# A change to a kernel

A Trainium2 kernel in raw Bass. Each change is traced through the code before it is run; then its result is given, and at the end why.

## The inputs

From the reference program:

~~~python
D_MODEL = 2048
BATCH = 1
SEQ = 256
DEPTH = 1
DEC_BATCH = 8
DEC_SEQ = 8
PAST_LEN = 2048
PAGE_SIZE = 128
D_MIX = 2 * D_MODEL
D_SSM = D_MIX // 2
D_CONV = D_MIX - D_SSM
SSD_HEAD_DIM = 64
SSD_HEADS = D_SSM // SSD_HEAD_DIM
SSD_GROUPS = 4
SSD_REP = SSD_HEADS // SSD_GROUPS
SSD_STATE = 128
SSD_CONV_W = 4
SSD_CHUNK = 128
D_XBC = D_SSM + 2 * SSD_GROUPS * SSD_STATE
CONF_CONV_W = 31
D_FF = 4 * D_MODEL
Z_END = D_SSM
XBC_END = Z_END + D_XBC
DT_END = XBC_END + SSD_HEADS
N_IN = DT_END + 2 * D_CONV
EPS = 1e-6
kernel_name = "hymba_ssd_conformer_sandwich_decoder_step"
_drawn_inputs = setup_inputs
def setup_inputs(seed: int = 0) -> dict:
    key = jax.random.key(seed)
    ks = jax.random.split(key, 24)
    nrm = lambda k, s, sc: jax.random.normal(k, s, jnp.float32) * sc
    dt0 = jnp.exp(jax.random.uniform(ks[8], (DEPTH, SSD_HEADS), jnp.float32) * (math.log(0.1) - math.log(0.001)) + math.log(0.001))
    dt_bias = dt0 + jnp.log(-jnp.expm1(-dt0))
    a_log = jnp.log(jax.random.uniform(ks[9], (DEPTH, SSD_HEADS), jnp.float32, 1.0, 16.0))
    return {
        "x_prompt": nrm(ks[0], (BATCH, SEQ, D_MODEL), 1.0),
        "x_sample": nrm(ks[1], (DEC_BATCH, DEC_SEQ, D_MODEL), 1.0),
        "state_ssm": nrm(ks[2], (DEPTH, DEC_BATCH, SSD_HEADS, SSD_HEAD_DIM, SSD_STATE), 0.3),
        "state_ssd_conv": nrm(ks[3], (DEPTH, DEC_BATCH, SSD_CONV_W - 1, D_XBC), 1.0),
        "state_conformer_conv": nrm(ks[4], (DEPTH, DEC_BATCH, CONF_CONV_W - 1, D_CONV), 0.5),
        "w_in": nrm(ks[5], (DEPTH, D_MODEL, N_IN), D_MODEL ** -0.5),
        "ssd_conv_w": nrm(ks[6], (DEPTH, SSD_CONV_W, D_XBC), SSD_CONV_W ** -0.5),
        "ssd_conv_b": nrm(ks[7], (DEPTH, D_XBC), 0.02),
        "dt_bias": dt_bias,
        "a_log": a_log,
        "d_skip": 1.0 + nrm(ks[10], (DEPTH, SSD_HEADS), 0.1),
        "ssd_norm_w": 1.0 + nrm(ks[11], (DEPTH, D_SSM), 0.05),
        "conf_conv_w": nrm(ks[12], (DEPTH, CONF_CONV_W, D_CONV), CONF_CONV_W ** -0.5),
        "conf_conv_b": nrm(ks[13], (DEPTH, D_CONV), 0.02),
        "conf_norm_w": 1.0 + nrm(ks[14], (DEPTH, D_CONV), 0.05),
        "conf_norm_b": nrm(ks[15], (DEPTH, D_CONV), 0.02),
        "w_out": nrm(ks[16], (DEPTH, D_MIX, D_MODEL), D_MIX ** -0.5),
        "norm_pre_mix": 1.0 + nrm(ks[17], (DEPTH, D_MODEL), 0.05),
        "norm_post_mix": 1.0 + nrm(ks[18], (DEPTH, D_MODEL), 0.05),
        "norm_pre_mlp": 1.0 + nrm(ks[19], (DEPTH, D_MODEL), 0.05),
        "norm_post_mlp": 1.0 + nrm(ks[20], (DEPTH, D_MODEL), 0.05),
        "w_up": nrm(ks[21], (DEPTH, D_MODEL, D_FF), D_MODEL ** -0.5),
        "w_down": nrm(ks[22], (DEPTH, D_FF, D_MODEL), D_FF ** -0.5),
    }
def setup_inputs(seed=0):
    import zlib
    import numpy as np
    out = dict(_drawn_inputs(seed))
    spreads = {}
    factors = {'conf_conv_b': 3.335, 'conf_norm_b': 6.93}
    for name, (base, spread) in spreads.items():
        noise = np.random.default_rng([zlib.crc32(name.encode()), seed]).standard_normal(out[name].shape)
        drawn = base * np.exp(spread * noise) if base else spread * noise
        out[name] = __import__('jax').numpy.asarray(drawn.astype(out[name].dtype))
    for name, factor in factors.items():
        out[name] = (out[name] * factor).astype(out[name].dtype)
    return out
~~~

## The kernel

This version passes the check below. Parts that the changes do not touch are left out, as marked.

~~~python
from contextlib import ExitStack
import numpy as np
import concourse.bass as bass
from concourse import mybir
F32 = mybir.dt.float32
F32R = mybir.dt.float32r
BF16 = mybir.dt.bfloat16
ALU = mybir.AluOpType
ACT = mybir.ActivationFunctionType
ds = bass.ds
P = 128
D = 2048
NT = D // P
SEQ = 256
NB, DS = 8, 8
TOK = SEQ + NB * DS
HEADS, HD, GROUPS, STATE = 32, 64, 4, 128
D_XBC = D + 2 * GROUPS * STATE
NX = D_XBC // P
TAPS, XTAPS = 31, 4
HALO, XHALO = TAPS - 1, XTAPS - 1
# ... lines 22 to 27 left out
VLEN = PEXT + NB * SEXT
# ... lines 29 to 33 left out
R_CONV, R_CB, R_NW, R_NB, R_SSD, R_PREMIX, R_POSTMIX, R_PREMLP, R_POSTMLP, R_XW, R_XB, R_DSKIP = (
    1, 32, 33, 34, 35, 36, 37, 38, 39, 40, 44, 0)
NROW = 45
Q_DT, Q_GLU, Q_XBC, Q_Z, Q_WC, Q_WS, Q_MLP = 0, 1, 17, 29, 37, 45, 53
# ... lines 38 to 42 left out
class Steps:
    def __init__(self, sem):
        self.sem, self.at, self.made = sem, 0, 0
    def inc(self, ins):
        ins.then_inc(self.sem, 1)
        self.at = self.at + 1
        self.made += 1
        return self.at
    def enter(self, i, first, per):
        self.top, self.per, self.first = self.at, per, first
        self.at = (i - first) * per + self.top
        self.made = 0
    def leave(self, turns):
        assert self.made == self.per, (self.made, self.per)
        self.at = self.top + turns * self.per
def build(nc, x_prompt, x_sample, state_ssm, state_ssd_conv, state_conf, w_in, ssd_conv_w, ssd_conv_b,
# ... lines 59 to 61 left out
    with ExitStack() as ctx:
        def sem(name):
            return ctx.enter_context(nc.semaphore(name))
        slab = ctx.enter_context(nc.sbuf_tensor("slab", [P, 53200], F32, align_bytes=64))
        base = (int(nc.sbuf_base) - 53200 * 4)
        cursor = [0]
        def place(name, shape, dt=F32, at=None):
            size = int(np.prod(shape[1:])) * (2 if dt == BF16 else 4)
            size = -(-size // 32) * 8
            off = cursor[0] if at is None else at
            if at is None:
                cursor[0] += size
            assert off + size <= 53200, (name, off, size)
            return nc.alloc_sbuf_tensor_at(name, shape, dt, offset=base + 4 * off)
# ... lines 76 to 78 left out
        raw = place("raw", [P, 4, 4, 256])
        whi = place("whi", [P, 4, 4, 256], F32R)
        wlo = place("wlo", [P, 4, 4, 256], F32R)
        ar = cursor[0]
        cursor[0] += 22240
        vx = place("vx", [P, NT, VLEN], at=ar)
        xb = place("xb", [P, NX, TOK], at=ar + NT * VLEN)
# ... lines 86 to 89 left out
        sst = place("sst", [NB * XHALO, D_XBC], at=ar + 15360)
# ... lines 91 to 109 left out
        par = place("par", [P, NT, NROW])
        sw = place("sw", [P, NX, XTAPS + 1])
        ident = place("ident", [P, P])
# ... lines 113 to 125 left out
        sm = cursor[0]
        xs = place("xs", [P, NX, NB * XHALO])
        xe = place("xe", [P, 2, 2, XLEN])
        vst = place("vst", [P, 2, VNEW])
# ... lines 130 to 142 stand in the diff
        hb = place("hb", [HEADS, 3, TOK], BF16, at=ar + 18432 + 9 * TOK)
        wgt = place("wgt", [P, 2, TOK], at=sm)
        h0 = place("h0", [P, 2, NB, P], at=sm + 640)
        hout = place("hout", [P, NB, P], at=sm + 2688)
        ecb = place("ecb", [P, 192], at=sm + 3712)
# ... lines 148 to 151 left out
        sq2 = place("sq2", [P, 2, TOK], at=sm)
        acc2 = place("acc2", [P, 2, TOK], at=sm + 640)
        rh = place("rh", [P, 2, TOK], at=sm + 1280)
        hs = place("hs", [P, 2, TOK], at=sm + 1920)
        t4 = place("t4", [P, 4, TOK], at=sm + 2560)
# ... lines 157 to 166 stand in the diff
        par_in, cst_in, sst_in, dcol_in = sem("par_in"), sem("cst_in"), sem("sst_in"), sem("dcol_in")
        consts = sem("consts")
        x_trans, x_copied, t1_done = sem("x_trans"), sem("x_copied"), sem("t1_done")
        par_trans, par_done = sem("par_trans"), sem("par_done")
        rms_root, diag_done, rb_mm, rb_done = sem("rms_root"), sem("diag_done"), sem("rb_mm"), sem("rb_done")
        cst_trans, cst_done, sst_trans, sst_done = (
            sem("cst_trans"), sem("cst_done"), sem("sst_trans"), sem("sst_done"))
        xt_stored, halo_zero = sem("xt_stored"), sem("halo_zero")
# ... lines 175 to 181 stand in the diff
            sem("mean_mm"), sem("mean_done"), sem("cent_done"), sem("sq_ready"), sem("sq_used"),
            sem("var_root"), sem("cn_done"), sem("silu_done"))
        bt_ready, bt_trans, btok_ready, bm_ready, cb_done = (
            sem("bt_ready"), sem("bt_trans"), sem("btok_ready"), sem("bm_ready"), sem("cb_done"))
        xst_ready, xtile_trans, xd_ready, seg_done, exp_done, mixw_done = (
            sem("xst_ready"), sem("xtile_trans"), sem("xd_ready"), sem("seg_done"), sem("exp_done"),
            sem("mixw_done"))
        h0_in = [sem("h0_in0"), sem("h0_in1")]
        h0_trans, h0t_ready, pstart_done, hts_ready = (
            sem("h0_trans"), sem("h0t_ready"), sem("pstart_done"), sem("hts_ready"))
        selt_ready = sem("selt_ready")
        ecb_mm, ecb_ready, st_done, hnew_done, pst_done, y_done, y_read, g_done = (
            sem("ecb_mm"), sem("ecb_ready"), sem("st_done"), sem("hnew_done"), sem("pst_done"),
            sem("y_done"), sem("y_read"), sem("g_done"))
        hout_out, pst_out = sem("hout_out"), sem("pst_out")
        gss_done, gn_mm, gn_root, gn_done = sem("gss_done"), sem("gn_mm"), sem("gn_root"), sem("gn_done")
        xr_in, acc_done, rms_mm, root2, rb2_done, t4_done, x1_done = (
            sem("xr_in"), sem("acc_done"), sem("rms_mm"), sem("root2"), sem("rb2_done"), sem("t4_done"),
            sem("x1_done"))
        rh_done, hs_done, hhi_done, hid_ready = sem("rh_done"), sem("hs_done"), sem("hhi_done"), sem("hid_ready")
        ot_trans, ot_copied, y_out, old_rows = sem("ot_trans"), sem("ot_copied"), sem("y_out"), sem("old_rows")
# ... lines 203 to 211 left out
        def v_sample1(t, lo, hi):
            return vx[:, t, PEXT:VLEN].rearrange("p (b j) -> p b j", b=NB)[:, :, lo:hi]
        def seqs(ap):
            return ap.rearrange("p (b j) -> p b j", b=NB)
# ... lines 216 to 218 left out
        @block.sync
        def _(sp):
            for c in range(2):
# ... lines 222 to 231 stand in the diff
            def body(mat, pair0, cols, i):
                for p in range(2):
                    for kq in range(4):
                        load(mat[:, 4 * kq:4 * kq + 4, ds(cols[p] , 256)], pair0 + 2 * i + p, kq)
            with sp.Fori(0, 8) as i:
# ... lines 237 to 254 left out
        def _(pool):
            st = Steps(pool_step)
            pool.dma_start(prow[R_CONV:R_CONV + TAPS, :], conf_conv_w[0]).then_inc(par_in, 16)
# ... lines 258 to 261 left out
            pool.dma_start(prow[R_XW:R_XW + XTAPS, :], ssd_conv_w[0, :, 0:D]).then_inc(par_in, 16)
            pool.dma_start(prow[R_XB:R_XB + 1, :], ssd_conv_b[:, 0:D]).then_inc(par_in, 16)
            pool.dma_start(dsk[:], d_skip).then_inc(dsk_in, 16)
            pool.dma_start(prow2[0:XTAPS, :], ssd_conv_w[0, :, D:D_XBC]).then_inc(par_in, 16)
            pool.dma_start(prow2[XTAPS:XTAPS + 1, :], ssd_conv_b[:, D:D_XBC]).then_inc(par_in, 16)
# ... lines 267 to 303 left out
            pool.affine_select(out=blk[:], in_=blk[:], compare_op=ALU.is_ge, fill=0.0, base=64 + DS - 1,
                               pattern=[[DS, NB]], channel_multiplier=-1).then_inc(consts, 1)
# ... lines 306 to 308 left out
            pool.dma_start(sst[:], state_ssd_conv[0].rearrange("b j d -> (b j) d")).then_inc(sst_in, 16)
            pool.dma_start(dcol[:, 0:1], dt_bias.rearrange("o h -> h o")).then_inc(dcol_in, 16)
            pool.dma_start(dcol[:, 1:2], a_log.rearrange("o h -> h o")).then_inc(dcol_in, 16)
            pool.dma_start(s_cc[0, :, 0:HALO - DS, :], state_conf[0, :, DS:HALO, :]).then_inc(old_rows, 16)
# ... lines 313 to 316 left out
            pool.memset(vx[:, :, 0:HALO], 0.0).then_inc(halo_zero, 1)
            def plain():
                pool.sem_inc(pool_turn, 1)
            def gather_v(i):
                pool.wait_ge(read_dve, i + 1)
                if not (isinstance(i, int) and i == 0):
                    pool.wait_ge(vt_done, i)
                plain()
                pool.tensor_copy(vst[:, :, 0:HALO], v_prompt(2 * i, 2, SEQ, PEXT))
                for n in range(2):
                    last = pool.tensor_copy(seqs(vst[:, n, HALO:VNEW]), v_sample1(2 * i + n, HALO, SEXT))
                last.then_inc(vst_ready, 1)
            def store_v(i):
                pool.wait_ge(vtok_ready, i + 1)
                pool.dma_start(p_cc[0, 0, :, ds(256 * i, 256)], vtok[0:HALO, :]).then_inc(vout, 16)
                pool.dma_start(s_cc[0, :, HALO - DS:HALO, ds(256 * i, 256)], vtok[HALO:VNEW, :]
                               ).then_inc(vout, 16)
            def sum_tile(j):
                pool.wait_ge(conv_turn, j + 2)
                pool.wait_ge(pool_step, st.at)
                plain()
# ... lines 338 to 351 stand in the diff
                    pool.wait_ge(xwt_done, i)
                plain()
                pool.tensor_copy(xw[:, p, :, 0:XHALO], xe[:, p, :, XPEXT - XHALO:XPEXT])
                for n in range(2):
                    last = pool.tensor_copy(
                        seqs(xw[:, p, n, XHALO:XNEW]), seqs(xe[:, p, n, XPEXT:XLEN])[:, :, XSEXT - XHALO:XSEXT])
                last.then_inc(xw_ready, 1)
            def store_x(i):
                pool.wait_ge(xtok_ready, i + 1)
# ... lines 361 to 381 stand in the diff
                g = zg[:, 4 * i + j, :]
                if j == 0:
                    st.inc(pool.tensor_tensor(gss[:, i, :], g, g, ALU.mult))
                    return
                v = st.inc(pool.tensor_tensor(sqp[:], g, g, ALU.mult))
# ... lines 387 to 400 left out
            pool.sem_inc(gss_done, 1)
# ... lines 402 to 415 left out
            with pool.Fori(0, 8) as r:
                st.enter(r, 0, 2)
                pool.wait_ge(read_dve, 8 + r + 1)
                square_pair(2 * r)
                st.leave(8)
            pool.sem_inc(acc_done, 1)
# ... lines 422 to 428 left out
            pool.sem_inc(acc_done, 1)
# ... lines 430 to 433 left out
            for r in range(8):
                pool.wait_ge(read_dve, 32 + r + 1)
# ... lines 436 to 440 left out
            pool.sem_inc(acc_done, 1)
# ... lines 442 to 445 left out
        def _(act):
            st = Steps(act_step)
            def split(pair, kq, width=256):
                act.wait_ge(raw_ready[kq], 16 * (pair + 1))
                if not (isinstance(pair, int) and pair == 0):
                    act.wait_ge(weights_used, 4 * pair + kq - 3)
                act.activation(whi[:, kq, :, 0:width], raw[:, kq, :, 0:width], ACT.Copy).then_inc(hi_done, 1)
            def ahead(pair0, i, c):
                split(pair0 + 2 * i + (c + 2) // 4, (c + 2) % 4)
# ... lines 455 to 471 left out
            act.activation(sw[:, 0:NT, :], par[:, :, R_XW:R_XB + 1], ACT.Copy).then_inc(par_done, 1)
            act.wait_ge(rb_mm, 1)
            act.activation(rb[:], ps[:, 4, 0:TOK], ACT.Copy).then_inc(rb_done, 1)
# ... lines 475 to 477 left out
            for t in range(NT):
                act.wait_ge(x_trans, t + 1)
                act.activation(xt0[:, t, :], ps[:, t % 4, 0:TOK], ACT.Copy).then_inc(x_copied, 1)
# ... lines 481 to 485 left out
            split(Q_DT, 2, P)
            split(Q_DT, 3, P)
            split(Q_GLU, 0)
# ... lines 489 to 503 stand in the diff
                    act.wait_ge(dcol_in, 32)
                    act.activation(hw[:, 0, :], ps[0:HEADS, 4, 0:TOK], ACT.Identity, bias=dcol[:, 0:1]
# ... lines 506 to 518 left out
            def sigmoid(i):
                act.wait_ge(weights_used, 4 * (Q_GLU + 2 * i) + 4)
                if not (isinstance(i, int) and i == 0):
                    act.wait_ge(read_dve, i)
                act.activation(sg[:], gemm_bank(0), ACT.Sigmoid).then_inc(read_act, 1)
            def v_rows(i):
                act.wait_ge(vt_done, i + 1)
# ... lines 526 to 540 stand in the diff
                        v_rows(i - 1)
            glu(0)
            with act.Fori(1, 8) as i:
                glu(i)
            def xbc_evac(i, p):
                r = 2 * i + p
                act.wait_ge(weights_used, 4 * (Q_XBC + r) + 4)
                if not (isinstance(i, int) and i == 0):
                    act.wait_ge(xconv_done, r - 1)
                    act.wait_ge(xw_ready, r - 1)
                buf = xe[:, p, :, XPEXT:XLEN].rearrange("p n (b j) -> p n b j", b=NB)
# ... lines 552 to 562 stand in the diff
                act.wait_ge(xwt_done, i + 1)
                if not (isinstance(i, int) and i == 0):
                    act.wait_ge(xout, 32 * i)
                act.activation(xtok[:], ps[0:XNEW, 5, :], ACT.Copy).then_inc(xtok_ready, 1)
            def xbc(i):
# ... lines 568 to 573 stand in the diff
                        xbc_evac(i, 0)
                    if c == 5:
                        xbc_silu(i, 0)
                        if first:
                            v_rows(7)
                        else:
# ... lines 580 to 586 stand in the diff
            def z_silu(i, p):
                act.wait_ge(weights_used, 4 * (Q_Z + 2 * i + p) + 4)
                act.activation(zg[:, ds(4 * i + 2 * p, 2), :], gemm_bank(p), ACT.Silu).then_inc(read_act, 1)
# ... lines 590 to 595 stand in the diff
                        x_rows(5)
                    if c == 3:
                        z_silu(i, 0)
                    if c == 7:
                        z_silu(i, 1)
# ... lines 601 to 611 left out
            for c in range(8):
                ahead(Q_Z, 3, c)
                if c == 1:
                    act.wait_ge(mean_mm, 1)
                    act.activation(rb[:], ps[:, 4, 0:TOK], ACT.Copy, scale=1.0 / D).then_inc(mean_done, 1)
# ... lines 617 to 623 left out
            act.activation(rb[:], ps[:, 4, 0:TOK], ACT.Sqrt, bias=eps[:, 0:1], scale=1.0 / D).then_inc(var_root, 1)
# ... lines 625 to 630 left out
            def conf_hi(t):
                act.wait_ge(silu_done, t + 1)
                if t == 0:
                    act.wait_ge(weights_used, 4 * Q_WC)
                act.activation(ahi[:, t, 0:SEQ], vx[:, t, 0:SEQ], ACT.Copy)
                act.activation(seqs(ahi[:, t, SEQ:TOK]), v_sample1(t, 0, DS), ACT.Copy).then_inc(ahi_done, 1)
# ... lines 637 to 641 left out
            def stage_x(T):
                if not (isinstance(T, int) and T == 0):
                    act.wait_ge(xtile_trans, T)
                act.activation(xst[:], xb[:, T, :], ACT.Copy).then_inc(xst_ready, 1)
            def stage_b(i):
                if not (isinstance(i, int) and i == 0):
                    act.wait_ge(cb_done, i)
                act.activation(bt[:], xb[:, NT + i, :], ACT.Copy).then_inc(bt_ready, 1)
# ... lines 650 to 659 left out
            def wc(i, final=False):
                for j in range(4):
                    T = 4 * i + j
                    first = isinstance(i, int) and i == 0 and j == 0
# ... lines 664 to 724 left out
            act.activation(rb[:], ps[:, 4, 0:TOK], ACT.Sqrt, bias=eps[:, 0:1], scale=1.0 / D).then_inc(root2, 1)
# ... lines 726 to 731 left out
            def up(q, i, start=False):
                for c in range(8):
# ... lines 734 to 738 left out
                    if c % 4 == 3:
# ... lines 740 to 744 left out
                        act.activation(hhi[:, ds(4 * i + 2 * p, 2), :], hs[:], ACT.Copy).then_inc(hhi_done, 1)
            def down(q, i, last=False):
                for c in range(8):
                    if not (last and c >= 6):
                        ahead(q_down(q), i, c)
                    if c % 4 == 3 and isinstance(q, int) and q == 0:
                        p = c // 4
                        act.wait_ge(weights_used, 4 * (q_down(q) + 2 * i + p) + 4)
# ... lines 753 to 770 left out
            act.activation(rb[:], ps[:, 4, 0:TOK], ACT.Sqrt, bias=eps[:, 0:1], scale=1.0 / D).then_inc(root2, 1)
# ... lines 772 to 787 left out
        @block.vector
        def _(dve):
            st = Steps(dve_step)
# ... lines 791 to 798 stand in the diff
            dve.wait_ge(consts, 3)
            v = st.inc(dve.reciprocal(ss[:, 0:3], ss[:, 0:3]))
            dve.wait_ge(dve_step, v)
            for c in range(3):
                last = dve.tensor_scalar(diag[:, c, :], ident[:], ss[:, c:c + 1], None, ALU.mult)
# ... lines 804 to 814 left out
            for t in range(NT):
# ... lines 816 to 818 left out
                dve.tensor_tensor(t1[:, t % 2, :], ps[:, t % 4, 0:TOK], rb[:], ALU.mult).then_inc(t1_done, 1)
# ... lines 820 to 826 left out
            def chain(ins):
                dve.wait_ge(dve_step, st.inc(ins))
# ... lines 829 to 831 left out
            def dt_part(c):
# ... lines 833 to 853 left out
                if c == 3:
# ... lines 855 to 866 left out
                    dve.tensor_tensor(seqs(hw[:, DL, SEQ:TOK]),
                                      seqs(hw[:, E, SEQ:TOK])[:, :, DS - 1:DS].to_broadcast([HEADS, NB, DS]),
                                      seqs(hw[:, E, SEQ:TOK]), ALU.subtract).then_inc(dt_dve, 1)
# ... lines 870 to 876 left out
                if c in (5, 6):
                    r, dst = ((E, cum3), (ECUM, ecum3))[c - 5]
# ... lines 879 to 888 left out
            def make_v(i):
                dve.wait_ge(weights_used, 4 * (Q_GLU + 2 * i + 1) + 4)
                dve.wait_ge(read_act, i + 1)
                dve.tensor_tensor(v_prompt(2 * i, 2, HALO, PEXT), ps[:, 2:4, 0:SEQ], sg[:, :, 0:SEQ], ALU.mult)
                for n in range(2):
                    last = dve.tensor_tensor(v_sample1(2 * i + n, HALO, SEXT), seqs(ps[:, 2 + n, SEQ:TOK]),
# ... lines 895 to 926 stand in the diff
                            dve.wait_ge(halo_zero, 1)
                            dve.wait_ge(cst_done, NT)
                    else:
                        conv(i - 1, c)
                    if c == 7:
                        make_v(i)
            glu(0)
            with dve.Fori(1, 8) as i:
                st.enter(i, 1, CONV_STEPS)
                glu(i)
                st.leave(7)
# ... lines 938 to 965 stand in the diff
                    if c == 7:
                        xconv(i, 1)
            xbc(0)
            with dve.Fori(1, 6) as i:
                st.enter(i, 1, CONV_STEPS + 2 * XCONV_STEPS)
                xbc(i)
# ... lines 972 to 978 stand in the diff
                st.enter(i, 1, CONV_STEPS)
                z(i)
                st.leave(2)
            def on_group(gg, op, sem_, chained):
                m = rb[:, 0:SEQ].unsqueeze(1).to_broadcast([P, 4, SEQ])
                dve.tensor_tensor(v_prompt(4 * gg, 4, 0, SEQ), v_prompt(4 * gg, 4, 0, SEQ), m, op)
                for n in range(4):
                    v = v_sample1(4 * gg + n, 0, DS)
# ... lines 987 to 993 stand in the diff
                    dve.wait_ge(msum_done, 1)
                    for gg in range(4):
                        on_group(gg, ALU.subtract, cent_done, False)
            dve.wait_ge(var_root, 1)
            v = st.inc(dve.reciprocal(rb[:], rb[:]))
            dve.wait_ge(dve_step, v)
# ... lines 1000 to 1002 left out
            for t in range(NT):
                dve.wait_ge(ahi_done, NT + t + 1)
                dve.tensor_tensor(alo[:, t, 0:SEQ], vx[:, t, 0:SEQ], ahi[:, t, 0:SEQ].bitcast(F32), ALU.subtract)
                dve.tensor_tensor(seqs(alo[:, t, SEQ:TOK]), v_sample1(t, 0, DS),
                                  seqs(ahi[:, t, SEQ:TOK].bitcast(F32)), ALU.subtract).then_inc(act_ready, 1)
            xt3 = ps[:, 4, 0:384].rearrange("p (c h d) -> p c h d", c=3, h=2)
            def wc(i):
                for j in range(4):
                    T = 4 * i + j
                    first = isinstance(i, int) and i == 0 and j == 0
# ... lines 1013 to 1048 left out
                    dve.wait_ge(dve_step, v)
                    dve.tensor_tensor(pst[:], ps[:, 4, P:2 * P], s0s[:], ALU.add).then_inc(pst_done, 1)
# ... lines 1051 to 1055 left out
                    dve.wait_ge(dve_step, v2)
                    dve.tensor_tensor(ysum[:, P:TOK], ysum[:, P:TOK], yoff[:], ALU.add).then_inc(y_read, 1)
# ... lines 1058 to 1095 left out
            for g in range(4):
# ... lines 1097 to 1101 left out
                for n in range(4):
                    t = 4 * g + n
                    dve.scalar_tensor_tensor(out=mix[:, t, :], in0=t4[:, n, :],
                                             scalar=par[:, t, R_POSTMIX:R_POSTMIX + 1], in1=xr[:, t, :],
                                             op0=ALU.mult, op1=ALU.add).then_inc(x1_done, 1)
# ... lines 1107 to 1115 left out
            def up(q, i, start=False):
                for c in range(8):
# ... lines 1118 to 1122 left out
                    if c % 4 == 3:
                        p = c // 4
                        n = 8 * q + 2 * i + p
                        dve.wait_ge(weights_used, 4 * (q_up(q) + 2 * i + p) + 4)
# ... lines 1127 to 1132 left out
            def down(q, i, last=False):
                for c in range(8):
                    if not (last and c >= 6):
                        ahead(q_down(q), i, c)
                    if c % 4 == 3 and not (isinstance(q, int) and q == 0):
                        p = c // 4
                        dve.wait_ge(weights_used, 4 * (q_down(q) + 2 * i + p) + 4)
                        m = ya[:, ds(4 * i + 2 * p, 2), :]
                        dve.tensor_tensor(m, gemm_bank(p), m, ALU.add).then_inc(read_dve, 1)
# ... lines 1142 to 1147 left out
            with dve.Fori(1, 3) as q:
# ... lines 1149 to 1152 left out
                dve.wait_ge(read_dve, 8 * q + 16)
# ... lines 1154 to 1160 left out
            dve.wait_ge(dve_step, v)
            dve.wait_ge(read_dve, 40)
            for g in range(4):
# ... lines 1164 to 1167 left out
                for n in range(4):
                    t = 4 * g + n
                    dve.scalar_tensor_tensor(out=mix[:, t, :], in0=t4[:, n, :],
                                             scalar=par[:, t, R_POSTMLP:R_POSTMLP + 1], in1=mix[:, t, :],
                                             op0=ALU.mult, op1=ALU.add).then_inc(x1_done, 1)
# ... lines 1173 to 1179 stand in the diff
                        kk = 4 * kq + k
                        wh, wl = whi[:, kq, k, n * P:(n + 1) * P], wlo[:, kq, k, n * P:(n + 1) * P]
                        pe.matmul(out, wh, hi[:, kk, :], start=(kk == 0), stop=False)
                        pe.matmul(out, wh, lo[:, kk, :], start=False, stop=False)
                        last = pe.matmul(out, wl, hi[:, kk, :], start=False, stop=(kk == NT - 1))
                last.then_inc(weights_used, 1)
# ... lines 1186 to 1208 left out
            pe.matmul(ps[:, 4, P:SEQ], ones[:], diag[:, 1, :], start=True, stop=True)
            pe.matmul(ps[:, 4, SEQ:TOK], ones[:], diag[:, 2, 0:64], start=True, stop=True).then_inc(rb_mm, 1)
            for t in range(4, NT):
                turn_x(t)
# ... lines 1213 to 1231 stand in the diff
                pe.wait_ge(act_ready, 4 * kq + 4)
                granule(Q_DT, kq, 4, ahi, alo, tiles=1)
            def turn_dt():
                pe.wait_ge(dt_dve, 3)
                for c, off in enumerate((0, P, TOK - P)):
                    last = pe.transpose(ps[:, 4, c * 96:(c + 1) * 96], hst[:, off:off + P], ident[0:96, 0:96])
                last.then_inc(dt_trans, 1)
# ... lines 1239 to 1245 stand in the diff
                    last = pe.transpose(ps[0:VNEW, 5, n * P:(n + 1) * P], vst[:, n, :], ident[:])
                last.then_inc(vt_done, 1)
            def glu(i):
                first = isinstance(i, int) and i == 0
                for p in range(2):
                    if first:
                        pe.wait_ge(x_copied, NT)
                    elif p == 0:
                        pe.wait_ge(read_act, i)
                    else:
                        pe.wait_ge(read_dve, i)
# ... lines 1257 to 1266 stand in the diff
                            turn_v(i - 1)
            glu(0)
            with pe.Fori(1, 8) as i:
                glu(i)
# ... lines 1271 to 1281 left out
            def xbc(i):
                first = isinstance(i, int) and i == 0
                for p in range(2):
                    if first:
                        pe.wait_ge(*((read_act, 8) if p == 0 else (read_dve, 8)))
                    else:
                        pe.wait_ge(read_act, 8 + 2 * i + p - 1)
                    for kq in range(4):
                        granule(Q_XBC + 2 * i + p, kq, 2 * p, ahi, alo)
                        if p == 1 and kq == 0:
                            turn_v(7) if first else turn_xw(i - 1)
# ... lines 1293 to 1295 left out
            def z(i, tail=False):
                for p in range(2):
                    pe.wait_ge(read_act, 20 + 2 * i + p - 1)
                    for kq in range(4):
                        granule(Q_Z + 2 * i + p, kq, 2 * p, ahi, alo)
                        if isinstance(i, int) and i == 0 and p == 1 and kq == 0:
                            turn_xw(5)
                        if tail and p == 0 and kq == 0:
                            pe.wait_ge(msum_done, 1)
                            pe.wait_ge(dt_ready, 1)
                            pe.matmul(ps[:, 4, 0:TOK], ones[:], msum[:], start=True, stop=True
                                      ).then_inc(mean_mm, 1)
                        if tail and p == 1:
                            pe.wait_ge(sq_ready, kq + 1)
                            if kq == 0:
                                pe.wait_ge(mean_done, 1)
                            for n in range(4):
                                last = pe.matmul(ps[:, 4, 0:TOK], ones[:], sqb[:, n, :],
                                                 start=(kq == 0 and n == 0), stop=(kq == 3 and n == 3))
                            last.then_inc(sq_used, 1)
# ... lines 1316 to 1319 left out
            def scan_front(i, j):
                T = 4 * i + j
                first = isinstance(i, int) and i == 0 and j == 0
# ... lines 1323 to 1375 left out
            def scan_back(i, j):
                T = 4 * i + j
                first = isinstance(i, int) and i == 0 and j == 0
# ... lines 1379 to 1402 left out
            def wc(i):
                first = isinstance(i, int) and i == 0
# ... lines 1405 to 1508 left out
~~~

## The check

Each version is built for the chip and then run in the instruction-level simulator with its race detector on. The run must end, and the outputs must be finite and agree with the reference within bounds. A version can fail by a data race, a semaphore race, a deadlock, NaN or inf, wrong values, a read of memory that it has not written, or a refusal by the build. The simulator fills memory that was never written with NaN and refuses most reads of bytes that still belong to an earlier tile.

## Change 1, to the kernel above

~~~diff
--- before.py
+++ after.py
@@ -130,13 +130,14 @@
         vtok = place("vtok", [VNEW, 256])
         xw = place("xw", [P, 2, 2, XNEW])
         xtok = place("xtok", [XNEW, 512])
-        vacc = place("vacc", [P, TOK])
+        vacc = place("vacc", [P, 2, TOK])
         sg = place("sg", [P, 2, TOK])
         msum = place("msum", [P, TOK])
+        own = cursor[0]
         sqb = place("sqb", [P, 4, TOK])
-        t1 = place("t1", [P, 2, TOK], at=sm + 4320)
-        ss = place("ss", [P, 4], at=sm + 4960)
-        diag = place("diag", [P, 3, P], at=sm + 4968)
+        t1 = place("t1", [P, 2, TOK], at=own)
+        ss = place("ss", [P, 4], at=own + 640)
+        diag = place("diag", [P, 3, P], at=own + 648)
         dsk = place("dsk", [1, HEADS], at=sm)
         hw = place("hw", [HEADS, 8, TOK], at=ar + 18432)
         hst = place("hst", [96, TOK], at=ar + 18432 + 8 * TOK)
@@ -157,10 +158,11 @@
         rb2 = place("rb2", [P, TOK], at=sm + 3840)
         ps = ctx.enter_context(nc.psum_tensor("ps", [P, 8, 512], F32))
         raw_ready = [sem(f"raw_ready{s}") for s in range(4)]
-        hi_done, lo_done, weights_used = sem("hi_done"), sem("lo_done"), sem("weights_used")
+        hi_done, weights_used = sem("hi_done"), sem("weights_used")
+        lo_done = [sem(f"lo_done{s}") for s in range(4)]
         ahi_done, act_ready = sem("ahi_done"), sem("act_ready")
         read_act, read_dve = sem("read_act"), sem("read_dve")
-        pool_turn = sem("pool_turn")
+        pool_turn, act_turn = sem("pool_turn"), sem("act_turn")
         act_step, dve_step, pool_step = sem("act_step"), sem("dve_step"), sem("pool_step")
         x_in = [sem(f"x_in{c}") for c in range(3)]
         dsk_in = sem("dsk_in")
@@ -175,7 +177,7 @@
         dt_act, dt_dve, dt_trans, dt_ready = sem("dt_act"), sem("dt_dve"), sem("dt_trans"), sem("dt_ready")
         vst_ready, vt_done, vtok_ready, vout = (
             sem("vst_ready"), sem("vt_done"), sem("vtok_ready"), sem("vout"))
-        conv_turn, msum_done = sem("conv_turn"), sem("msum_done")
+        conv_turn, conv_begun, msum_done = sem("conv_turn"), sem("conv_begun"), sem("msum_done")
         xconv_done, xb_done, xw_ready, xwt_done, xtok_ready, xout = (
             sem("xconv_done"), sem("xb_done"), sem("xw_ready"), sem("xwt_done"), sem("xtok_ready"), sem("xout"))
         mean_mm, mean_done, cent_done, sq_ready, sq_used, var_root, cn_done, silu_done = (
@@ -222,10 +224,8 @@
                 sp.dma_start(xn[:, c, :], x_prompt[0, c * P:(c + 1) * P, :]).then_inc(x_in[c], 16)
             sp.dma_start(xn[0:NB * DS, 2, :], x_sample.rearrange("b s d -> (b s) d")).then_inc(x_in[2], 16)
             def load(src, pair, kq, width=256):
-                if isinstance(pair, int) and pair == 0:
-                    pass
-                else:
-                    sp.wait_ge(lo_done, 4 * pair + kq - 3)
+                if not (isinstance(pair, int) and pair == 0):
+                    sp.wait_ge(lo_done[kq], pair)
                 sp.dma_start(raw[:, kq, :, 0:width], src).then_inc(raw_ready[kq], 16)
             for kq in range(4):
                 load(in_k[:, 4 * kq:4 * kq + 4, COL_DT:COL_DT + P], Q_DT, kq, P)
@@ -338,14 +338,27 @@
                 pool.tensor_tensor(msum[:, 0:SEQ], msum[:, 0:SEQ], vx[:, j, 0:SEQ], ALU.add)
                 st.inc(pool.tensor_tensor(seqs(msum[:, SEQ:TOK]), seqs(msum[:, SEQ:TOK]),
                                           v_sample1(j, 0, DS), ALU.add))
-            gather_v(0)
+            def split(pair0, i, c):
+                pair, kq = pair0 + 2 * i + (c + 2) // 4, (c + 2) % 4
+                pool.wait_ge(hi_done, 4 * pair + kq + 1)
+                pool.tensor_tensor(wlo[:, kq, :, :], raw[:, kq, :, :], whi[:, kq, :, :].bitcast(F32),
+                                   ALU.subtract).then_inc(lo_done[kq], 1)
+            def glu(i):
+                first = isinstance(i, int) and i == 0
+                split(Q_GLU, i, 1)
+                split(Q_GLU, i, 3)
+                split(Q_GLU, i, 5)
+                if not first:
+                    store_v(i - 1)
+                split(Q_GLU, i, 7)
+                gather_v(i)
+                if not first:
+                    sum_tile(i - 1)
+            glu(0)
             with pool.Fori(1, 8) as i:
                 st.enter(i, 1, 1)
-                store_v(i - 1)
-                sum_tile(i - 1)
-                gather_v(i)
+                glu(i)
                 st.leave(7)
-            store_v(7)
             def gather_x(i, p):
                 pool.wait_ge(read_act, 8 + 2 * i + p + 1)
                 if p == 0 and not (isinstance(i, int) and i == 0):
@@ -361,21 +374,39 @@
                 pool.dma_start(p_sc[0, 0, :, ds(512 * i, 512)], xtok[0:XHALO, :]).then_inc(xout, 16)
                 pool.dma_start(s_sc[0].rearrange("b j d -> (b j) d")[:, ds(512 * i, 512)], xtok[XHALO:XNEW, :]
                                ).then_inc(xout, 16)
-            gather_x(0, 0)
-            gather_x(0, 1)
-            sum_tile(7)
+            def xbc(i):
+                split(Q_XBC, i, 1)
+                split(Q_XBC, i, 3)
+                gather_x(i, 0)
+                split(Q_XBC, i, 5)
+                if isinstance(i, int) and i == 0:
+                    store_v(7)
+                else:
+                    store_x(i - 1)
+                split(Q_XBC, i, 7)
+                gather_x(i, 1)
+                sum_tile(7 + i)
+            xbc(0)
             with pool.Fori(1, 6) as i:
                 st.enter(i, 1, 1)
-                gather_x(i, 0)
-                store_x(i - 1)
-                gather_x(i, 1)
-                sum_tile(7 + i)
+                xbc(i)
                 st.leave(5)
-            store_x(5)
-            for j in range(13, 16):
-                sum_tile(j)
+            def z(i):
+                for c in (1, 3, 5):
+                    split(Q_Z, i, c)
+                if isinstance(i, int) and i == 0:
+                    store_x(5)
+                split(Q_Z, i, 7)
+                sum_tile(13 + i)
+            z(0)
+            with pool.Fori(1, 3) as i:
+                st.enter(i, 1, 1)
+                z(i)
+                st.leave(2)
             pool.wait_ge(pool_step, st.at)
             pool.sem_inc(msum_done, 1)
+            for c in (1, 3, 5, 7):
+                split(Q_Z, 3, c)
             def square_tile(i, j):
                 pool.wait_ge(g_done, 4 * i + j + 1)
                 plain()
@@ -489,15 +520,14 @@
             split(Q_GLU, 1)
             def conv_states(batch):
                 act.wait_ge(xt_stored, 16)
-                for t in range(4 * batch, 4 * batch + 4):
+                for t in range(2 * batch, 2 * batch + 2):
                     act.wait_ge(cst_trans, t + 1)
                     act.activation(v_sample1(t, 0, HALO), ps[:, 6 + t % 2, 0:NB * HALO].rearrange(
                         "p (b j) -> p b j", b=NB), ACT.Copy).then_inc(cst_done, 1)
-            def xconv_states():
-                act.wait_ge(sst_trans, 1)
-                act.activation(xs[:, 0:12, :], ps[:, 7, 0:288].rearrange("p (t r) -> p t r", t=12), ACT.Copy)
-                act.activation(xs[:, 12:24, :], ps[:, 5, 0:288].rearrange("p (t r) -> p t r", t=12), ACT.Copy
-                               ).then_inc(sst_done, 1)
+            def xconv_states(h):
+                act.wait_ge(sst_trans, h + 1)
+                act.activation(xs[:, 12 * h:12 * h + 12, :], ps[:, 5, 0:288].rearrange("p (t r) -> p t r", t=12),
+                               ACT.Copy).then_inc(sst_done, 1)
             def dt_part(c):
                 if c == 0:
                     act.wait_ge(weights_used, 4)
@@ -526,15 +556,25 @@
                 if not (isinstance(i, int) and i == 0):
                     act.wait_ge(vout, 32 * i)
                 act.activation(vtok[:], ps[0:VNEW, 5, 0:256], ACT.Copy).then_inc(vtok_ready, 1)
+            def conv_begin(j):
+                act.wait_ge(conv_turn, j + 1)
+                for e, k in ((0, TAPS - 1), (1, TAPS - 2)):
+                    w = par[:, j, R_CONV + k:R_CONV + k + 1]
+                    func, b = (ACT.Copy, 0.0) if e else (ACT.Identity, par[:, j, R_CB:R_CB + 1])
+                    act.activation(vacc[:, e, 0:SEQ], vx[:, j, k:k + SEQ], func, scale=w, bias=b)
+                    last = act.activation(seqs(vacc[:, e, SEQ:TOK]), v_sample1(j, k, k + DS), func, scale=w,
+                                          bias=b)
+                last.then_inc(conv_begun, 1)
             def glu(i):
                 for c in range(8):
                     ahead(Q_GLU, i, c)
+                    if c == 0 and not (isinstance(i, int) and i == 0):
+                        conv_begin(i - 1)
                     if isinstance(i, int) and i == 0:
                         dt_part(c)
-                        if 1 <= c <= 4:
-                            conv_states(c - 1)
-                        if c == 5:
-                            xconv_states()
+                        conv_states(c)
+                        if c in (2, 4):
+                            xconv_states(c // 2 - 1)
                     if c == 3:
                         sigmoid(i)
                     if c == 5 and not (isinstance(i, int) and i == 0):
@@ -552,11 +592,16 @@
                 act.activation(buf[:, :, :, 0:XHALO],
                                xs[:, ds(4 * i + 2 * p, 2), :].rearrange("p n (b j) -> p n b j", b=NB), ACT.Copy)
                 act.activation(xe[:, p, :, XHALO:XPEXT], ps[:, 2 * p:2 * p + 2, 0:SEQ], ACT.Copy)
+                for n in range(2):
+                    t = 4 * i + 2 * p + n
+                    act.activation(xb[:, t, :], ps[:, 2 * p + n, 0:TOK], ACT.Identity,
+                                   scale=sw[:, t, XTAPS - 1:XTAPS], bias=sw[:, t, XTAPS:XTAPS + 1])
                 act.activation(buf[:, :, :, XHALO:XSEXT],
                                ps[:, 2 * p:2 * p + 2, SEQ:TOK].rearrange("p n (b j) -> p n b j", b=NB),
                                ACT.Copy).then_inc(read_act, 1)
             def xbc_silu(i, p):
                 act.wait_ge(xconv_done, 2 * i + p + 1)
+                act.sem_inc(act_turn, 1)
                 t = xb[:, ds(4 * i + 2 * p, 2), :]
                 act.activation(t, t, ACT.Silu).then_inc(xb_done, 1)
             def x_rows(i):
@@ -568,6 +613,8 @@
                 first = isinstance(i, int) and i == 0
                 for c in range(8):
                     ahead(Q_XBC, i, c)
+                    if c == 0:
+                        conv_begin(7 + i)
                     if c == 1 and not first:
                         xbc_silu(i - 1, 1)
                     if c == 3:
@@ -580,7 +627,7 @@
                             x_rows(i - 1)
                     if c == 7:
                         xbc_evac(i, 1)
-            act.wait_ge(sst_done, 1)
+            act.wait_ge(sst_done, 2)
             xbc(0)
             with act.Fori(1, 6) as i:
                 xbc(i)
@@ -590,6 +637,8 @@
             def z(i):
                 for c in range(8):
                     ahead(Q_Z, i, c)
+                    if c == 0:
+                        conv_begin(13 + i)
                     if isinstance(i, int) and i == 0 and c == 1:
                         xbc_silu(5, 1)
                     if isinstance(i, int) and i == 0 and c == 5:
@@ -791,8 +840,10 @@
             def split(pair, kq, width=256):
                 dve.wait_ge(hi_done, 4 * pair + kq + 1)
                 dve.tensor_tensor(wlo[:, kq, :, 0:width], raw[:, kq, :, 0:width],
-                                  whi[:, kq, :, 0:width].bitcast(F32), ALU.subtract).then_inc(lo_done, 1)
-            def ahead(pair0, i, c):
+                                  whi[:, kq, :, 0:width].bitcast(F32), ALU.subtract).then_inc(lo_done[kq], 1)
+            def ahead(pair0, i, c, shared=False):
+                if shared and c % 2:
+                    return
                 split(pair0 + 2 * i + (c + 2) // 4, (c + 2) % 4)
             dve.memset(vacc[:], 0.0).then_inc(conv_turn, 1)
             dve.wait_ge(rms_root, 1)
@@ -895,32 +946,33 @@
                                              seqs(sg[:, n, SEQ:TOK]), ALU.mult)
                 last.then_inc(read_dve, 1)
                 dve.wait_ge(read_dve, i + 1)
-            CUTS = [31, 27, 23, 19, 15, 11, 7, 3, 0]
-            tap_at = [0, 0]
+            CUTS = [29, 29, 25, 21, 17, 13, 9, 4, 0]
+            part_at = [0] * 4
             def conv(j, c):
-                acc = (vacc[:, 0:SEQ], seqs(vacc[:, SEQ:TOK]))
                 if c == 0:
-                    dve.wait_ge(conv_turn, j + 1)
+                    return
+                if c == 1:
+                    dve.wait_ge(conv_begun, j + 1)
                 for k in range(CUTS[c] - 1, CUTS[c + 1] - 1, -1):
-                    w = par[:, j, R_CONV + k:R_CONV + k + 1]
+                    e = k % 2
+                    acc = (vacc[:, e, 0:SEQ], seqs(vacc[:, e, SEQ:TOK]))
                     src = (vx[:, j, k:k + SEQ], v_sample1(j, k, k + DS))
-                    out = acc if k else src
                     for s in range(2):
-                        if k == TAPS - 1:
-                            ins = dve.tensor_scalar(acc[s], src[s], w, par[:, j, R_CB:R_CB + 1],
-                                                    ALU.mult, ALU.add)
-                        else:
-                            dve.wait_ge(dve_step, tap_at[s])
-                            ins = dve.scalar_tensor_tensor(out=out[s], in0=src[s], scalar=w, in1=acc[s],
-                                                           op0=ALU.mult, op1=ALU.add)
-                        if k == 0 and s == 1:
-                            ins.then_inc(conv_turn, 1)
-                        else:
-                            tap_at[s] = st.inc(ins)
-            CONV_STEPS = 2 * TAPS - 1
+                        if k < TAPS - 4:
+                            dve.wait_ge(dve_step, part_at[2 * e + s])
+                        part_at[2 * e + s] = st.inc(dve.scalar_tensor_tensor(
+                            out=acc[s], in0=src[s], scalar=par[:, j, R_CONV + k:R_CONV + k + 1], in1=acc[s],
+                            op0=ALU.mult, op1=ALU.add))
+                if c == 7:
+                    dve.wait_ge(dve_step, part_at[0])
+                    st.inc(dve.tensor_tensor(vx[:, j, 0:SEQ], vacc[:, 0, 0:SEQ], vacc[:, 1, 0:SEQ], ALU.add))
+                    dve.wait_ge(dve_step, part_at[1])
+                    dve.tensor_tensor(v_sample1(j, 0, DS), seqs(vacc[:, 0, SEQ:TOK]), seqs(vacc[:, 1, SEQ:TOK]),
+                                      ALU.add).then_inc(conv_turn, 1)
+            CONV_STEPS = 2 * (TAPS - 2) + 1
             def glu(i):
                 for c in range(8):
-                    ahead(Q_GLU, i, c)
+                    ahead(Q_GLU, i, c, shared=True)
                     if isinstance(i, int) and i == 0:
                         dt_part(c)
                         if c == 7:
@@ -938,28 +990,25 @@
             def xconv(i, p):
                 dve.wait_ge(read_act, 8 + 2 * i + p + 1)
                 last_at = [0] * 4
-                for k in range(XTAPS - 1, -1, -1):
+                for k in range(XTAPS - 2, -1, -1):
                     for n in range(2):
                         t = 4 * i + 2 * p + n
                         src = (xe[:, p, n, k:k + SEQ], seqs(xe[:, p, n, XPEXT:XLEN])[:, :, k:k + DS])
                         dst = (xb[:, t, 0:SEQ], seqs(xb[:, t, SEQ:TOK]))
                         w = sw[:, t, k:k + 1]
                         for s in range(2):
-                            if k == XTAPS - 1:
-                                ins = dve.tensor_scalar(dst[s], src[s], w, sw[:, t, XTAPS:XTAPS + 1],
-                                                        ALU.mult, ALU.add)
-                            else:
+                            if k < XTAPS - 2:
                                 dve.wait_ge(dve_step, last_at[2 * n + s])
-                                ins = dve.scalar_tensor_tensor(out=dst[s], in0=src[s], scalar=w, in1=dst[s],
-                                                               op0=ALU.mult, op1=ALU.add)
+                            ins = dve.scalar_tensor_tensor(out=dst[s], in0=src[s], scalar=w, in1=dst[s],
+                                                           op0=ALU.mult, op1=ALU.add)
                             if k == 0 and n == 1 and s == 1:
                                 ins.then_inc(xconv_done, 1)
                             else:
                                 last_at[2 * n + s] = st.inc(ins)
-            XCONV_STEPS = 4 * XTAPS - 1
+            XCONV_STEPS = 4 * (XTAPS - 1) - 1
             def xbc(i):
                 for c in range(8):
-                    ahead(Q_XBC, i, c)
+                    ahead(Q_XBC, i, c, shared=True)
                     conv(7 + i, c)
                     if c == 3:
                         xconv(i, 0)
@@ -972,7 +1021,7 @@
                 st.leave(5)
             def z(i):
                 for c in range(8):
-                    ahead(Q_Z, i, c)
+                    ahead(Q_Z, i, c, shared=True)
                     conv(13 + i, c)
             z(0)
             with dve.Fori(1, 3) as i:
@@ -987,7 +1036,7 @@
                     last = dve.tensor_tensor(v, v, seqs(rb[:, SEQ:TOK]), op)
                 last.then_inc(sem_, 1)
             for c in range(8):
-                ahead(Q_Z, 3, c)
+                ahead(Q_Z, 3, c, shared=True)
                 if c == 1:
                     dve.wait_ge(mean_done, 1)
                     dve.wait_ge(conv_turn, NT + 1)
@@ -1173,7 +1222,7 @@
         @block.tensor
         def _(pe):
             def granule(pair, kq, bank, hi, lo, tiles=2):
-                pe.wait_ge(lo_done, 4 * pair + kq + 1)
+                pe.wait_ge(lo_done[kq], pair + 1)
                 for n in range(tiles):
                     out = ps[:, bank + n, 0:TOK]
                     for k in range(4):
@@ -1213,19 +1262,20 @@
             def turn_conv_states(batch):
                 pe.wait_ge(par_done, 1)
                 pe.wait_ge(cst_in, 32)
-                for t in range(4 * batch, 4 * batch + 4):
+                for t in range(2 * batch, 2 * batch + 2):
                     if t >= 2:
                         pe.wait_ge(cst_done, t - 1)
                     for h in range(2):
                         last = pe.transpose(ps[:, 6 + t % 2, h * 120:h * 120 + 120], cst[:, h, t * P:(t + 1) * P],
                                             ident[0:120, 0:120])
                     last.then_inc(cst_trans, 1)
-            def turn_xconv_states():
+            def turn_xconv_states(h):
                 pe.wait_ge(sst_in, 16)
-                pe.wait_ge(cst_done, NT)
-                for t in range(NX):
-                    last = pe.transpose(ps[:, 7 if t < 12 else 5, (t % 12) * 24:(t % 12) * 24 + 24],
-                                        sst[:, t * P:(t + 1) * P], ident[0:24, 0:24])
+                if h:
+                    pe.wait_ge(sst_done, h)
+                for t in range(12):
+                    last = pe.transpose(ps[:, 5, t * 24:t * 24 + 24], sst[:, (12 * h + t) * P:(12 * h + t + 1) * P],
+                                        ident[0:24, 0:24])
                 last.then_inc(sst_trans, 1)
             pe.wait_ge(rb_done, 1)
             for kq in range(4):
@@ -1239,7 +1289,7 @@
             def turn_v(i):
                 pe.wait_ge(vst_ready, i + 1)
                 if isinstance(i, int) and i == 0:
-                    pe.wait_ge(sst_done, 1)
+                    pe.wait_ge(sst_done, 2)
                 else:
                     pe.wait_ge(vtok_ready, i)
                 for n in range(2):
@@ -1257,10 +1307,10 @@
                     for kq in range(4):
                         granule(Q_GLU + 2 * i + p, kq, 2 * p, ahi, alo)
                         c = 4 * p + kq
-                        if first and 1 <= c <= 4:
-                            turn_conv_states(c - 1)
-                        if first and c == 5:
-                            turn_xconv_states()
+                        if first:
+                            turn_conv_states(c)
+                        if first and c in (2, 4):
+                            turn_xconv_states(c // 2 - 1)
                         if first and c == 6:
                             turn_dt()
                         if not first and p == 1 and kq == 0:
~~~

### Trace

1. Hunks in diff order.
 - Placement: `vacc` becomes `[P, 2, TOK]`. `t1`, `ss`, `diag` move to `own`, under `sqb`.
 - Semaphores: `lo_done` becomes four; `act_turn` and `conv_begun` are new.
 - SP: `load` waits on `lo_done[kq]`.
 - Pool: gains `split` for odd c, and `glu`, `xbc`, `z` bodies holding the gathers, stores and `sum_tile`.
 - ACT: `conv_states` in eight batches of two; `xconv_states(h)` in two halves through bank 5; new `conv_begin(j)` reads `vx` and writes `vacc`; `xbc_evac` seeds `xb` from PSUM; `sst_done` is waited for 2.
 - DVE: `ahead(shared=True)` skips odd c; `conv` has two partial sums and a final add; `xconv` starts at tap 2.
 - PE: waits on `lo_done[kq]`; the turns follow the new batches.

2. Space. `t1` takes 2*320 = 640 words, `ss` 8, `diag` 384, in total 1032 from `own`. `sqb` has 1280 words, so the overlay fits. It is used at the start, whereas `sqb` is a mean/variance buffer of the tail. `vacc` adds 320 words; `sg` and `msum` shift by the cursor. The total cannot be formed from the printed lines.

3. Who increments `lo_done[kq]`? The kq is (c+2)%4, so odd c gives kq 3, 1, 3, 1 on Pool and even c gives kq 2, 0, 2, 0 on DVE. At the hand-over, DVE makes `lo_done[3]` = 1 (pair 0) and Pool makes it 2 (pair 1). Pool's split waits `hi_done` >= 8. That hi split needs the second load of `raw[:, 3]`, and that load waits `lo_done[3]` >= 1. The two incrementers are thus ordered. At the exit, Pool's c = 7 of `split(Q_Z, 3, c)` gives pair 29+6+2 = 37, kq 1, which is the first Q_WC granule. DVE then resumes with pair 37 kq 2, and its kq 1 of pair 38 comes after a load that waits `lo_done[1]` >= 38. No gap and no double.

4. Is `wlo` free when Pool writes it? The hi split waits `weights_used` >= 4*pair+kq-3, meaning PE finished that slot's previous pair, and Pool waits for that hi split. Ordered through ACT.

5. Could Pool block the pipeline? In trip i, splits 1, 3, 5 cover pair 2i kq 3 and pair 2i+1 kq 1 and 3. `store_v(i-1)` waits `vtok_ready` >= i, made by ACT at c = 5 after `turn_v(i-1)`, which needs `gather_v(i-1)` from Pool's preceding trip. `gather_v(i)` needs `make_v(i)`, whose weights are all split by then. `sum_tile(i-1)` waits `conv_turn` >= i+1, made by DVE's `conv(i-1, 7)`, placed before `make_v(i)`. No cycle here. In `xbc`, `gather_x(i, 0)` stands after split 3 and waits for the ACT evacuation at c = 3, which needs only pair 2i. That closes too.

6. Step counts. `conv` handles k = 28..0: c = 1 gives 28..25, and c = 7 gives 3..0. That is 29 taps * 2 = 58, plus one counted final add = 59, and `CONV_STEPS` = 2*29+1 = 59. `xconv` has 3*4-1 = 11, matching 4*3-1. The final add waits `part_at[0]`, from k = 0, e = 0; the e = 1 parts come from k = 1, at lower `dve_step` values, so the cumulative count covers them.

7. PSUM turns. `turn_xconv_states(1)` reuses bank 5 after `sst_done` >= 1, and `turn_v(0)` after 2. ACT waits `sst_trans` >= h+1. `xs` halves are 0..11 and 12..23. `cst` banks 6 and 7 alternate, guarded by `cst_done` >= t-1, and bank 7 is no longer shared. Clean.

8. `xb` seed. ACT reads bank 2p+n and writes `xb[:, t, :]` before the instruction carrying `read_act`; DVE's `xconv` waits for that `read_act`. ACT is strict FIFO by the Trainium skill's ScalarE queue description (PSUM page). Operands are `[P, 1]` scale and bias from SBUF with an fp32 output, allowed for ACTIVATE on the ScalarE page.

9. `conv_begin(j)`: what orders its reads of `vx[:, j, ...]` after their writers? Its only wait is `act.wait_ge(conv_turn, j + 1)`. Tile j is written by DVE in `make_v(j // 2)`.
 - Middle trip, j = 2 in `glu(3)`: `conv_turn` >= 3 is made by the end of `conv(1)` in DVE's `glu(2)`, after `make_v(1)` and its `dve.wait_ge(read_dve, i + 1)`. Ordered.
 - j = 1 in `glu(2)`: `conv_turn` >= 2 comes at the end of `conv(0)` in DVE's `glu(1)`, after `make_v(0)`. Ordered.
 - j = 15 in `z(2)`: `conv_turn` >= 16 comes from `conv(14)`, well after `make_v(7)`. Ordered.
 - First, j = 0 in `glu(1)`: `conv_turn` >= 1 is met by `dve.memset(vacc[:], 0.0).then_inc(conv_turn, 1)`, the start-up memset. It says nothing about `make_v(0)`.

10. Does something else in ACT's stream cover j = 0? `conv_begin(0)` follows `ahead(Q_GLU, 1, 0)`, which is pair 3, kq 2. It waits `raw_ready[2]` >= 64 and `weights_used` >= 12+2-3 = 11. The load behind `raw_ready[2]` waits `lo_done[2]` >= 3, DVE's split at c = 4 of `glu(0)`. `make_v(0)` stands at c = 7 and waits `weights_used` >= 4*2+4 = 12. Eleven does not imply twelve, let alone a finished `make_v`. The preceding ACT split, pair 3 kq 1, rests on Pool's split c = 3, also earlier. `sigmoid(1)` has `act.wait_ge(read_dve, i)`, but at c = 3, after `conv_begin(0)`. ACT's `dt_part` is partly left out; its printed waits concern dt, and none names `read_dve`.

11. Replay of the timing. At `weights_used` = 11, ACT does one copy of 1024 elements and then reads `vx[:, 0, 30:286]` and `vx[:, 0, 29:285]`, and the sample columns 30..37 and 29..36. Meanwhile PE still runs the 24 matmuls of granule 12, and only afterwards does DVE write those columns. The read and the write are unordered, and the read can come first. The old `conv` ran on DVE itself behind `make_v(0)`, so moving the read to ACT lost that order. Column 29, zeroed by Pool's memset with `halo_zero`, has its printed wait only on DVE; no printed ACT wait covers it either.

12. If those columns were not yet written through `vx`, the premature read could also be refused, but the unordered pair exists on every schedule, so the race likely ranks first. The other new access, `vacc` between ACT and DVE, is closed by `dve.wait_ge(conv_begun, j + 1)` one way and `conv_turn` the other. The forecast is a data race on `vx` tile 0 between ACT's `conv_begin(0)` and DVE's `make_v(0)`. The uncertainty is a hidden wait in ACT's left-out dt lines.

Verdict before the run: it fails with a data race (chance of passing: 7 in 100).

### Result

The version failed with a data race.

~~~text
RaceCondition: Single-core race (core 0)
WRITE(vx_54) without proper synchronization with prior op READ(vx_54) which is Activation instruction #83, but this WRITE is only synchronized with Activation instructions through #81.
Prior Instruction I-1481 : ACT Activation out=[dt.float32@vacc_101_set:[[640, 128], [1, 256]]] in=[dt.float32@vx_54_set:R[Activation_tmp_1465][[9440, 128], [1, 256]], dt.float32@par_79_set:R[Activation_tmp_1473][[720, 128], [1, 1]], dt.float32@par_79_set:R[Activation_tmp_1479][[720, 128], [1, 1]], 0] func=ActivationFunctionType.Identity 
Current Instruction I-3665 : DVE TensorTensor wait:S[read_act]>=1 out=[dt.float32@vx_54_set+30:[[9440, 128], [590, 2], [1, 256]]] in=[dt.float32@ps_set+1024:[[4096, 128], [512, 2], [1, 256]], dt.float32@sg_102_set:[[640, 128], [320, 2], [1, 256]]] op=AluOpType.mult 
~~~

## Trying a fix

Steps 9 to 11 found it: the prior READ is `conv_begin(0)`'s Identity activation of `vx[:, 0, 30:286]`, and the current WRITE is `make_v(0)`, starting at element 30 of `vx`. ACT lacks a wait on `read_dve` before that read.

~~~diff
--- before.py
+++ after.py
@@ -570,4 +570,5 @@
                     ahead(Q_GLU, i, c)
                     if c == 0 and not (isinstance(i, int) and i == 0):
+                        act.wait_ge(read_dve, i)
                         conv_begin(i - 1)
                     if isinstance(i, int) and i == 0:
~~~

For i = 1 the wait needs `make_v(0)` complete; DVE's earlier waits on `halo_zero` and `cst_done` carry the halo columns with it. No cycle appears: `make_v(i - 1)` needs `sigmoid(i - 1)` and granules whose high halves ACT split in its preceding trip, and `sigmoid(i)` already waits for the same count. No step count or space changes. The remaining risk is a second fault in the moved `xb` seed, the split semaphores or left-out lines. Chance of passing: 85 in 100.

The patched version passed the check.

The run confirms that `act.wait_ge(read_dve, i)` cures the race and that nothing hidden behind it fails; the patched version was not run on a chip. From i = 2 on, `conv_turn` already orders the read, so there the wait also holds the read behind `make_v(i - 1)`, which it does not need. A wait for 1 would suffice, untested. "ACT split in its preceding trip" is false for pair 2i - 1, kq 0 and 1: those are split earlier.

## Why change 1 failed

The rule, from the Trainium skill's overview page, is that engines run independently and synchronize only through semaphores. Before the change the first tap ran on DVE, after `make_v(0)` and its `dve.wait_ge(read_dve, i + 1)`, so that wait protected the read. A chip could convolve values not yet produced, so it could give wrong values too.

The trace in hindsight. The forecast was right. Step 9 decided it, and step 10 holds in that no other printed ACT wait before the read stands for a finished `make_v(0)`.

Step 10's comparison of 11 with 12 is not what leaves the pair unordered, and the timing in step 11 is false. `conv_states(7)` stands before `conv_begin(0)` in ACT's stream and waits for `cst_trans` >= 16, which PE makes after granule 12. So `weights_used` has reached 12 and PE's 24 matmuls are over before ACT reads; only DVE's write is still unordered.

Step 3 is false where it calls pair 37, kq 1 the first Q_WC granule: it is the second, after kq 0, which DVE splits at c = 6. The hand-over it describes still holds.

Step 5 is false where it says the c = 3 evacuation "needs only pair 2i". For i > 0 `xbc_evac(i, 0)` also waits for `xconv_done` and `xw_ready` >= 2i - 1, and `conv_begin(7 + i)` stands before it. Earlier trips meet these, so no cycle follows.

Step 10 left open ACT's unprinted dt lines; the message settles that no wait there orders the pair. The refused read of step 12 did not show in the run. Step 11 is also false where it says that no printed ACT wait covers column 29. ACT's split of pair 3, kq 1, stands before `conv_begin(0)` and waits for a load that waits for `lo_done[1]` >= 3. Pool makes that count in `glu(0)`, after its memset of `vx`, so the zeroed column was ordered before the read even without the patch.

To carry over. When the first step of a loop-carried chain moves to another engine, check for trip 0 which increment meets its wait: a start-up increment may vouch only for the accumulator, while the old engine's own wait protected the input.
